# A change to a kernel

A Trainium2 kernel in Tile. Each change is traced through the code before it is run; then its result is given, and at the end why.

## The inputs

From the reference program:

~~~python
D_MODEL = 2048
BATCH = 1
SEQ = 512
DEPTH = 1
PLE_DIM = 256
RW_HEADS = 16
RW_HEAD_DIM = 64
RW_WIDTH = RW_HEADS * RW_HEAD_DIM
DECAY_LORA = 64
AAA_LORA = 64
FOX_HEADS = 16
FOX_HEAD_DIM = 64
FOX_WIDTH = FOX_HEADS * FOX_HEAD_DIM
Q_BLOCK = 128
NORM_EPS = 1e-6
GN_EPS = 64e-5
RW_COLS = 4 * RW_WIDTH + DECAY_LORA + AAA_LORA
FOX_COLS = 4 * FOX_WIDTH + FOX_HEADS
GATE_COLS = 2 * D_MODEL
N_IN = RW_COLS + FOX_COLS + GATE_COLS
kernel_name = 'hybrid_rwkv7_fox_gated_merge'
_first_inputs = setup_inputs
_narrow_inputs = setup_inputs
~~~

The reference program's inputs, by name, type and shape:

~~~text
x: float32 [1, 512, 2048]
p: float32 [1, 1, 512, 256]
norm_g: float32 [1, 2048]
w_in: float32 [1, 2048, 12432]
rw_shift_mu: float32 [1, 4224]
rw_w0: float32 [1, 1024]
rw_w_lora_up: float32 [1, 64, 1024]
rw_a0: float32 [1, 1024]
rw_a_lora_up: float32 [1, 64, 1024]
rw_k_k: float32 [1, 1024]
rw_k_a: float32 [1, 1024]
rw_r_k: float32 [1, 16, 64]
rw_ln_g: float32 [1, 1024]
rw_ln_b: float32 [1, 1024]
fox_b_f: float32 [1, 16]
w_up_rwkv: float32 [1, 1024, 2048]
w_up_fox: float32 [1, 1024, 2048]
w_out: float32 [1, 2048, 2048]
ple_proj: float32 [1, 256, 2048]
ple_gate_w: float32 [1, 2048, 2048]
ple_norm_g: float32 [1, 2048]
final_norm_g: float32 [2048]
~~~

## The kernel

This version passes the check below. Parts that the changes do not touch are left out, as marked.

~~~python
import math
from contextlib import ExitStack
import numpy as np
import concourse.bass as bass
import concourse.tile as tile
from concourse import mybir
from concourse.masks import make_identity
F32 = mybir.dt.float32
F32R = mybir.dt.float32r
AF = mybir.ActivationFunctionType
ALU = mybir.AluOpType
AX = mybir.AxisListType
PSUM = bass.MemoryType.PSUM
DRAM = bass.MemoryType.DRAM
P = 128
T = 512
D = 2048
KT = D // P
NPAIR = 8
NC = 8
C0 = math.exp(-0.5)
NORM_EPS = 1e-6
GN_EPS = 64e-5
NEG = -3.0e38
EARLY = 6
PC_NG, PC_PNG, PC_FNG = 0, 16, 32
PC_MU = 48
PC_W0, PC_A0, PC_KK, PC_KA, PC_RK = 81, 89, 97, 105, 113
PC_LNG, PC_LNB = 121, 137
PC_BF = 153
PC_N = 154
LAT = 1.0
class Tensor:
    def __init__(self, eng):
        self.eng, self.t = eng, 0.0
    def matmul(self, out, lhsT, rhs, start, stop):
        m, n = lhsT.free_size(), rhs.free_size()
        self.eng.matmul(out, lhsT, rhs, start=start, stop=stop)
        if rhs.dtype == F32R:
            self.t += max(m / 1.2, n / 2.4) + 3
        else:
            self.t += max(2 * m / 1.2, 4 * n / 2.4) + 6
    def transpose(self, out, in_, ident):
        self.eng.transpose(out, in_, ident)
        self.t += 110
class Streams:
    WAIT = "wait"
    def __init__(self, pe):
        self.pe, self.live = pe, []
    def spawn(self, gen):
        self.live.append([self.pe.t, gen])
    def drive(self, main):
        waiting = False
        while True:
# ... lines 55 to 65 left out
            try:
                waiting = next(main) == self.WAIT
            except StopIteration:
                break
        assert not self.live
def build(tc, a, out, dbg=None):
    nc = tc.nc
    ctx = ExitStack()
    dbg = dbg or {}
    v, s, g, dma = nc.vector, nc.scalar, nc.gpsimd, nc.sync
    pe = Tensor(nc.tensor)
    const = ctx.enter_context(tc.tile_pool(name="const", bufs=1))
    wp = ctx.enter_context(tc.tile_pool(name="wp", bufs=3))
    dr = ctx.enter_context(tc.tile_pool(name="dr", bufs=2, space=DRAM))
    act = ctx.enter_context(tc.tile_pool(name="act", bufs=32))
    psm = ctx.enter_context(tc.tile_pool(name="psm", bufs=2, space=PSUM))
    slabs = []
    AHEAD = 4
    made = [0]
    def plan(src, n, nk=KT, slab=8):
        ids = []
        for c in range(0, nk, slab):
            k = min(slab, nk - c)
            raw = [src[n, :, c * P : (c + k) * P], None]
            for j in range(0, k, 4):
                ids.append(len(slabs))
                slabs.append([raw, j, min(4, k - j), None])
        return ids
    def piece(i):
        while made[0] <= min(i + min(AHEAD, 1 + i), len(slabs) - 1):
            one = slabs[made[0]]
            raw, j, k, _ = one
            if raw[1] is None:
                w = raw[0].free_size()
                raw[1] = wp.tile([P, 1024], F32, tag="raw", bufs=2, name=f"raw{made[0]}")
                dma.dma_start(raw[1][:, :w], raw[0])
            n = k * P
            src = raw[1][:, j * P : j * P + n]
            hi = wp.tile([P, 512], F32R, tag="hi", bufs=5, name=f"hi{made[0]}")
            lo = wp.tile([P, 512], F32R, tag="lo", bufs=5, name=f"lo{made[0]}")
            s.copy(hi[:, :n], src)
            v.tensor_tensor(lo[:, :n], src, hi[:, :n].bitcast(F32), op=ALU.subtract)
            one[3] = (hi, lo)
            made[0] += 1
        return slabs[i][3]
    def step(ps, w, x, start, stop):
        pe.matmul(ps, w[0], x[0], start=start, stop=False)
        pe.matmul(ps, w[0], x[1], start=False, stop=False)
        pe.matmul(ps, w[1], x[0], start=False, stop=stop)
    def product(ps, ids, xs):
        n = len(xs)
        for kt in range(n):
            hi, lo = piece(ids[kt // 4])
            k = slice((kt % 4) * P, (kt % 4 + 1) * P)
            step(ps, (hi[:, k], lo[:, k]), xs[kt], kt == 0, kt == n - 1)
            yield
    def psmain(name):
        return psm.tile([P, T], F32, tag="main", name=name)
    w_lora, w_rw, w_fx, w_gate, w_up, w_out, w_pp, w_pg = [], {}, {}, {}, {}, [], [], []
    def lay_plan():
        first, second = plan(a["w_lora"], 0, slab=4), plan(a["w_mix"], 0, slab=4)
        slabs[:] = [slabs[i] for pair in zip(first, second) for i in pair]
        w_lora.extend(range(0, 8, 2))
        w_rw[0, 0] = range(1, 8, 2)
        for p in range(NPAIR):
            for i in range(4):
                if (p, i) != (0, 0):
                    w_rw[p, i] = plan(a["w_mix"], 8 * p + i)
            for i in range(4):
                w_fx[p, i] = plan(a["w_mix"], 8 * p + 4 + i)
        for n in range(KT + EARLY):
            if n < KT:
                w_gate[0, n] = plan(a["w_gate"], n)
            if n >= EARLY:
                w_up[0, n - EARLY] = plan(a["w_up_rw"], n - EARLY, 8)
        for n in range(KT):
            w_gate[1, n] = plan(a["w_gate"], KT + n)
            w_up[1, n] = plan(a["w_up_fox"], n, 8)
        for n in range(KT):
            w_out.append(plan(a["w_out"], n))
        for n in range(KT):
            if n % 4 == 0:
                w_pp.append(plan(a["w_pp"], n // 4, 8))
            w_pg.append(plan(a["w_pg"], n))
    lay_plan()
    pc = const.tile([P, PC_N], F32, name="pc")
    nc.scalar.dma_start(pc, a["pc"])
    ident = const.tile([P, P], F32, name="ident")
    make_identity(nc, ident)
    ones = const.tile([P, P], F32, name="ones")
    g.memset(ones, 1.0)
    bones = const.tile([P, P], F32, name="bones")
    g.memset(bones, 0.0)
    g.memset(bones[0:64, 0:64], 1.0)
    g.memset(bones[64:128, 64:128], 1.0)
    incl = const.tile([P, P], F32, name="incl")
    g.affine_select(out=incl, in_=ones, pattern=[[1, P]], compare_op=ALU.is_ge, fill=0.0, base=0, channel_multiplier=-1)
    sm = const.tile([P, P], F32, name="sm")
    for h in range(2):
        hs = slice(64 * h, 64 * h + 64)
        g.affine_select(out=sm[hs, 0:64], in_=ones[hs, 0:64], pattern=[[1, 64]], compare_op=ALU.is_gt, fill=0.0, base=0, channel_multiplier=-1)
        g.affine_select(out=sm[hs, 64:128], in_=ones[hs, 0:64], pattern=[[1, 64]], compare_op=ALU.is_ge, fill=0.0, base=0, channel_multiplier=-1)
    rmask = const.tile([P, NC, 64], F32, name="rmask")
    g.memset(rmask, 1.0)
    g.memset(rmask[:, :, 0:1], 0.0)
    ninit = const.tile([P, 8, 32], F32, name="ninit")
# ... lines 172 to 175 left out
    mhalf = const.tile([P, NC], F32, name="mhalf")
    g.memset(mhalf, -0.5)
    omu = const.tile([P, 33], F32, name="omu")
    v.tensor_scalar(omu, pc[:, PC_MU : PC_MU + 33], -1.0, 1.0, op0=ALU.mult, op1=ALU.add)
    hwa = const.tile([P, 16], F32, name="hwa")
    v.tensor_scalar(hwa, pc[:, PC_W0 : PC_W0 + 16], 0.5, None, op0=ALU.mult)
    omka = const.tile([P, 8], F32, name="omka")
    v.tensor_scalar(omka, pc[:, PC_KA : PC_KA + 8], -1.0, 1.0, op0=ALU.mult, op1=ALU.add)
    def rsqrt_mean(pool, ps, dst):
        m = pool.tile([P, T], F32, tag="sq", bufs=2, name="rs_m")
        y2 = pool.tile([P, T], F32, tag="sq", bufs=2, name="rs_y2")
        v.tensor_scalar(m, ps, 1.0 / D, NORM_EPS, op0=ALU.mult, op1=ALU.add)
        s.activation(dst, m, AF.Ln)
        s.activation(dst, dst, AF.Exp, scale=-0.5)
        v.tensor_tensor(y2, dst, dst, op=ALU.mult)
        v.tensor_tensor(y2, y2, m, op=ALU.mult)
        v.tensor_scalar(y2, y2, -0.5, 1.5, op0=ALU.mult, op1=ALU.add)
        v.tensor_tensor(dst, dst, y2, op=ALU.mult)
    rb = const.tile([P, T], F32, name="rb")
    la = const.tile([P, T], F32, name="la")
    lup = const.tile([P, 1024], F32, name="lup")
    cq = const.tile([P, 4, 16], F32, name="cq")
    cdr = dr.tile([16, T], F32, tag="cdr", bufs=1, name="cdr")
    ydr_rw = [dr.tile([P, T], F32, tag=f"yrw{p}", bufs=1, name=f"yrw{p}") for p in range(NPAIR)]
    ydr_fx = [dr.tile([P, T], F32, tag=f"yfx{p}", bufs=1, name=f"yfx{p}") for p in range(NPAIR)]
    sigp = ctx.enter_context(tc.tile_pool(name="sigp", bufs=2))
    mix = ExitStack()
    psx = mix.enter_context(tc.tile_pool(name="psx", bufs=1, space=PSUM))
    def shifted(pool, ps, mi, dst):
        zt = pool.tile([P, T + 1], F32, tag="zt", bufs=2, name=f"zt{mi}")
        g.memset(zt[:, 0:1], 0.0)
        v.tensor_tensor(zt[:, 1 : T + 1], ps, rb, op=ALU.mult)
        s.activation(dst, zt[:, 1 : T + 1], AF.Copy, scale=omu[:, mi : mi + 1])
        v.scalar_tensor_tensor(dst, zt[:, 0:T], pc[:, PC_MU + mi : PC_MU + mi + 1], dst, op0=ALU.mult, op1=ALU.add)
    xs = []
    small = {}
    def prelude():
        pre = ExitStack()
        xin = pre.enter_context(tc.tile_pool(name="xin", bufs=2))
        wf = xin.tile([P, 256], F32, bufs=1, name="wf")
        wfh = xin.tile([P, 256], F32R, bufs=1, name="wfh")
        wfl = xin.tile([P, 256], F32R, bufs=1, name="wfl")
# ... lines 218 to 221 left out
        acc = xin.tile([P, T], F32, bufs=1, name="acc")
        ps_l, ps_r = psmain("lora"), psmain("rw0_0")
        ps_f = psx.tile([P, T], F32, tag="A", bufs=2, name="fl")
        def load(kt):
            xt = xin.tile([P, T], F32, tag="xt", bufs=8, name=f"x{kt}")
            dma.dma_start(xt, a["xT"][kt])
            xh = act.tile([P, T], F32R, tag="b", name=f"xh{kt}")
            xl = act.tile([P, T], F32R, tag="b", name=f"xl{kt}")
# ... lines 230 to 235 left out
            else:
                sq = xin.tile([P, T], F32, tag="sq", bufs=2, name=f"sq{kt}")
                s.activation(sq, xt, AF.Square)
                g.tensor_tensor(acc, acc, sq, op=ALU.add)
        for kt in range(KT):
            while len(xs) <= min(kt + kt // 2, KT - 1):
                load(len(xs))
            if kt == 13:
                ps = psx.tile([P, T], F32, tag="A", bufs=2, name="ssq")
# ... lines 245 to 256 left out
        zf = sigp.tile([P, T], F32, tag="sg", bufs=2, name="zf")
# ... lines 258 to 261 left out
    def forget_gates():
        zf = small["zf"]
        yield 8000
        pt = psx.tile([P, 4, 16], F32, tag="A", bufs=2, name="zft")
        for i in range(4):
            pe.transpose(pt[:, i, :], zf[0:16, i * P : (i + 1) * P], ident[0:16, 0:16])
        u, e, q, w, lf = (const.tile([P, 4, 16], F32, name=f"fl_{n}") for n in "ueqwf")
        v.tensor_copy(u, pt)
        s.activation(e, u, AF.Abs)
        s.activation(e, e, AF.Exp, scale=-1.0)
        v.tensor_scalar(q, e, 2.0, None, op0=ALU.add)
        v.reciprocal(q, q)
        v.tensor_tensor(e, e, q, op=ALU.mult)
        v.tensor_tensor(q, e, e, op=ALU.mult)
        g.memset(w, 2.0 / 19)
        for n in range(17, 0, -2):
            v.tensor_tensor(w, w, q, op=ALU.mult)
            v.tensor_scalar(w, w, 2.0 / n, None, op0=ALU.add)
        v.tensor_tensor(w, w, e, op=ALU.mult)
        v.scalar_tensor_tensor(lf, u, 0.0, w, op0=ALU.min, op1=ALU.subtract)
        yield 11000
        pcq = psx.tile([P, 4, 16], F32, tag="A", bufs=2, name="pcq")
        for i in range(4):
            for j in range(i + 1):
                pe.matmul(pcq[:, i, :], incl if j == i else ones, lf[:, j, :], start=(j == 0), stop=(j == i))
        v.tensor_copy(cq, pcq)
        yield 1500
        pcr = psx.tile([16, T], F32, tag="A", bufs=2, name="pcr")
        for i in range(4):
            pe.transpose(pcr[:, i * P : (i + 1) * P], cq[:, i, :], ident)
        cr = sigp.tile([P, T], F32, tag="sg", bufs=2, name="cr")
        v.tensor_copy(cr[0:16], pcr)
        dma.dma_start(cdr, cr[0:16])
    def b2(name):
        return big.tile([P, T], F32, tag="b2", bufs=10, name=name)
    def b4(shape, name):
        return big.tile(shape, F32, tag="b4", bufs=8, name=name)
    def psa(shape, name):
        return psx.tile(shape, F32, tag="A", bufs=2, name=name)
    def c3(t):
        return t.rearrange("p (c t) -> p c t", t=64)
    def rw_mixer(p, r, k, vv, gg):
        col = lambda base: pc[:, base + p : base + p + 1]
        sg = b2(f"sg{p}")
        s.activation(sg, gg, AF.Tanh, scale=0.5)
        v.scalar_tensor_tensor(sg, sg, 1.0, gg, op0=ALU.add, op1=ALU.mult)
# ... lines 308 to 316 left out
        pw = big.tile([P, NC, 65], F32, tag="pw", bufs=1, name=f"pw{p}")
        g.memset(pw[:, :, 0:1], 1.0)
        s.activation(pw[:, :, 1:65], c3(lcs), AF.Exp, scale=-C0)
        s.activation(lcs, lcs, AF.Exp, scale=C0)
        ip = lcs
        pcs = big.tile([64, 2, NC, 1], F32, tag="pcs", bufs=2, name=f"pcs{p}")
# ... lines 323 to 326 left out
        s.activation(kr, k, AF.Copy, scale=col(PC_KK))
# ... lines 328 to 330 left out
        for c in range(NC):
            pe.matmul(pn[:, :, c], kr2[:, c * 64 : c * 64 + 64], bones[:, 0:128:64], start=True, stop=True)
        ns2 = big.tile([64, 2, NC, 1], F32, tag="ns2", bufs=2, name=f"ns2{p}")
        n2 = ns2.rearrange("p h c o -> p h (c o)")
# ... lines 335 to 344 left out
        v.tensor_tensor(bk[:, :, 0:64], c3(kr), c3(ip), op=ALU.mult)
        v.tensor_scalar(aa, aa, col(PC_KA), omka[:, p : p + 1], op0=ALU.mult, op1=ALU.add)
        v.tensor_tensor(k, k, aa, op=ALU.mult)
        v.tensor_tensor(bk[:, :, 64:128], c3(k), c3(ip), op=ALU.mult)
        v.scalar_tensor_tensor(r, r, col(PC_RK), k, op0=ALU.mult, op1=ALU.mult)
        yield 6000
        ps = psa([P, T], f"bo{p}")
        pe.matmul(ps, bones, r, start=True, stop=True)
        bv = b2(f"bv{p}")
        v.tensor_tensor(bv, ps, vv, op=ALU.mult)
        xst = b4([P, 2, NC, 64], f"xst{p}")
        xut = b4([P, 2, NC, 64], f"xut{p}")
        ps = psa([P, 4, 2, 64], f"vt{p}")
        for j in range(4):
            pe.transpose(ps[:, j], vv[:, j * P : (j + 1) * P], ident)
        for par in range(2):
            for dst in (xst, xut):
                s.copy(dst[64:128, :, par:NC:2, :].rearrange("p h j t -> p j h t"), ps[64 * par : 64 * par + 64])
        g.memset(xst[0:64, :, 0, :], 0.0)
        bkt = b4([P, NC, P], f"bkt{p}")
        for q in range(2):
            yield 1500
            ps = psa([P, 4, P], f"bkt{p}_{q}")
            for j in range(4):
                pe.transpose(ps[:, j], bk[:, 4 * q + j, :], ident)
            s.copy(bkt[:, 4 * q : 4 * q + 4, :], ps)
        ff = big.tile([P, 2, NC, P], F32, tag="ff", bufs=1, name=f"ff{p}")
        lt = b4([64, 2 * NC, 64], f"lt{p}")
        arb = b4([64, 2 * NC, 64], f"arb{p}")
        for h in range(2):
            hs = slice(64 * h, 64 * h + 64)
            s.copy(ff[0:64, h], ar[hs])
            for q in range(2):
                yield 1500
                ps = psa([P, 4, P], f"g{p}_{h}{q}")
                for j in range(4):
                    c = 4 * q + j
                    pe.matmul(ps[:, j], bk[hs, c, :], ar[hs, c, :], start=True, stop=True)
                cs = slice(8 * h + 4 * q, 8 * h + 4 * q + 4)
                v.tensor_tensor(lt[:, cs], ps[0:64, :, 0:64], ms[:, cs], op=ALU.mult)
                v.tensor_tensor(arb[:, cs], ps[0:64, :, 64:128],
# ... lines 386 to 388 left out
        ldr = dr.tile([32, 32, 32], F32, tag="ldr", name=f"ldr{p}")
        mdr = dr.tile([32, 32, 32], F32, tag="mdr", name=f"mdr{p}")
        for b in range(2):
            bs = slice(32 * b, 32 * b + 32)
            dma.dma_start(ldr[16 * b : 16 * b + 16].rearrange("c i t -> i c t"), lt[bs, :, bs])
        lr = b4([P, 32, 32], f"lr{p}")
        dma.dma_start(lr, ldr.unsqueeze(0).to_broadcast([4, 32, 32, 32]).rearrange("g q i t -> g q (i t)"))
        nn = big.tile([P, 8, 32], F32, tag="nn", bufs=1, name=f"nn{p}")
        tp = big.tile([P, 8, 32], F32, tag="tp", bufs=1, name=f"tp{p}")
        v.tensor_copy(nn, ninit)
        for j in range(31):
            m = 31 - j
            v.tensor_tensor(tp[:, :, 0:m], nn[:, :, j : j + 1].to_broadcast([P, 8, m]),
                            lr[:, j : j + 1, j + 1 : 32].to_broadcast([P, 8, m]), op=ALU.mult)
            v.tensor_tensor(nn[:, :, j + 1 : 32], nn[:, :, j + 1 : 32], tp[:, :, 0:m], op=ALU.add)
        dma.dma_start(mdr.rearrange("q (g r) t -> g q (r t)", r=8), nn.rearrange("p r t -> p (r t)"))
        mt = b4([64, 2 * NC, 64], f"mt{p}")
        g.memset(mt[32:64, :, 0:32], 0.0)
        for b in range(2):
            bs = slice(32 * b, 32 * b + 32)
            dma.dma_start(mt[bs, :, bs], mdr[16 * b : 16 * b + 16].rearrange("c i t -> i c t"))
        x3 = big.tile([64, 16, 32], F32, tag="x3", bufs=1, name=f"x3{p}")
        v.transpose(x3[0:32], mt[0:32, :, 0:32])
        yield 42000
        ps = psa([64, 16, 32], f"x3{p}")
        for i in range(16):
            pe.matmul(ps[32:64, i], lt[0:32, i, 32:64], x3[0:32, i, :], start=True, stop=True)
        s.copy(x3[32:64], ps[32:64])
        yield 1200
        ps = psa([32, 16, 32], f"x4{p}")
        for i in range(16):
            pe.matmul(ps[:, i], x3[32:64, i], mt[32:64, i, 32:64], start=True, stop=True)
        v.tensor_copy(mt[0:32, :, 32:64], ps)
        yield 1500
        py = psx.tile([P, NC, 64], F32, tag="Y", bufs=1, name=f"py{p}")
        for c in range(NC):
            pr = psx.tile([64, 2, 64], F32, tag="S", bufs=1, name=f"pr{p}_{c}")
            for h in range(2):
                pe.matmul(pr[:, h], ff[:, h, c, 0:64], xst[:, h, c, :], start=True, stop=True)
            for h in range(2):
                pe.matmul(py[64 * h : 64 * h + 64, c], ff[:, h, c, 64:128], xst[:, h, c, :], start=True, stop=False)
            rs = big.tile([64, 2, 64], F32, tag="rs", bufs=1, name=f"rs{p}_{c}")
            s.copy(rs, pr)
            yield 700
            pu = psx.tile([64, 2, 64], F32, tag="S", bufs=1, name=f"pu{p}_{c}")
            for h in range(2):
                pe.matmul(pu[:, h], mt[:, 8 * h + c, :], rs[:, h], start=True, stop=True)
            v.tensor_tensor(xut[0:64, :, c, :], pu, ns2[:, :, c, :].to_broadcast([64, 2, 64]), op=ALU.mult)
            yield 700
            for h in range(2):
                pe.matmul(py[64 * h : 64 * h + 64, c], arb[:, 8 * h + c, :], xut[0:64, h, c, :], start=False, stop=True)
            if c == NC - 1:
                break
            pS = psx.tile([64, 2, 64], F32, tag="S", bufs=1, name=f"ps{p}_{c}")
            for h in range(2):
                pe.matmul(pS[:, h], bkt[:, c, 64 * h : 64 * h + 64], xut[:, h, c, :], start=True, stop=True)
            st = big.tile([64, 2, 64], F32, tag="st", bufs=1, name=f"st{p}_{c}")
            v.tensor_tensor(st, pS, xst[0:64, :, c, :], op=ALU.add)
            v.tensor_tensor(xst[0:64, :, c + 1, :], st, pcs[:, :, c, :].to_broadcast([64, 2, 64]), op=ALU.mult)
            yield 1000
        mean = big.tile([P, NC, 1], F32, tag="mean", bufs=1, name=f"mean{p}")
        var = big.tile([P, NC], F32, tag="var", bufs=1, name=f"var{p}")
        rst = big.tile([P, NC, 1], F32, tag="rst", bufs=1, name=f"rst{p}")
        nt = big.tile([P, NC], F32, tag="nt", bufs=1, name=f"nt{p}")
        m1 = mean.rearrange("p c o -> p (c o)")
        r1 = rst.rearrange("p c o -> p (c o)")
        v.tensor_reduce(m1, py, axis=AX.X, op=ALU.add)
        v.tensor_scalar(m1, m1, 1.0 / 64, None, op0=ALU.mult)
        yc, sq = b2(f"yc{p}"), b2(f"ysq{p}")
        v.tensor_tensor(c3(yc), py, mean.to_broadcast([P, NC, 64]), op=ALU.subtract)
        s.activation(sq, yc, AF.Square)
        v.tensor_reduce(var, c3(sq), axis=AX.X, op=ALU.add)
        v.tensor_scalar(var, var, 1.0 / 64, GN_EPS, op0=ALU.mult, op1=ALU.add)
        g.tensor_tensor(r1, var, mhalf, op=ALU.pow)
        v.tensor_tensor(nt, r1, r1, op=ALU.mult)
        v.tensor_tensor(nt, nt, var, op=ALU.mult)
        v.tensor_scalar(nt, nt, -0.5, 1.5, op0=ALU.mult, op1=ALU.add)
        v.tensor_tensor(r1, r1, nt, op=ALU.mult)
        v.tensor_tensor(c3(yc), c3(yc), rst.to_broadcast([P, NC, 64]), op=ALU.mult)
        yield 8000
        ps = psa([P, 4, 2, 64], f"yt{p}")
# ... lines 470 to 479 left out
        v.scalar_tensor_tensor(yt, yt, 0.5, sg, op0=ALU.mult, op1=ALU.mult)
        dma.dma_start(ydr_rw[p], yt)
    def f2(name, bufs=None):
        return big.tile([P, T], F32, tag="f2", bufs=7, name=name)
    def psf(shape, name):
        return psx.tile(shape, F32, tag="F", bufs=1, name=name)
    def fox_mixer(p, q, k, vv, gg):
        sg = f2(f"fsg{p}")
        s.activation(sg, gg, AF.Tanh)
        v.scalar_tensor_tensor(sg, sg, 1.0, gg, op0=ALU.add, op1=ALU.mult)
        vt = f2(f"fvt{p}").rearrange("p (j d) -> p j d", d=P)
        yield 1000
        ps = psf([P, 4, P], f"fvt{p}")
# ... lines 493 to 495 left out
        po = psx.tile([P, T], F32, tag="O", bufs=1, name=f"po{p}")
        for h in range(2):
            hd = 2 * p + h
            hs = slice(64 * h, 64 * h + 64)
            cb = big.tile([P, T], F32, tag="cb", bufs=1, name=f"cb{hd}")
            dma.dma_start(cb, cdr[hd : hd + 1, :].to_broadcast([P, T]))
            yield 4000
            for i in range(4):
                n = (i + 1) * P
                dd = big.tile([P, T], F32, tag="dd", bufs=2, name=f"dd{hd}_{i}")
                g.tensor_scalar(dd[:, :n], cb[:, :n], -1.0, cq[:, i, hd : hd + 1], op0=ALU.mult, op1=ALU.add)
                g.affine_select(out=dd[:, n - P : n], in_=dd[:, n - P : n], pattern=[[-1, P]], compare_op=ALU.is_ge,
                                fill=NEG, base=0, channel_multiplier=1)
                nm = big.tile([P, 2], F32, tag="nm", bufs=4, name=f"nm{hd}_{i}")
                yield 1000
                lg = psf([P, T], f"lg{hd}_{i}")
                pe.matmul(lg[:, :n], q[hs, i * P : n], k[hs, 0:n], start=True, stop=True)
                v.tensor_tensor_reduce(dd[:, :n], lg[:, :n], dd[:, :n], -1.0, 3.4e38, op0=ALU.add, op1=ALU.min,
                                       accum_out=nm[:, 0:1])
                s.activation(dd[:, :n], dd[:, :n], AF.Exp, scale=-1.0, bias=nm[:, 0:1], accum_out=nm[:, 1:2])
                v.reciprocal(nm[:, 1:2], nm[:, 1:2])
                v.tensor_scalar(dd[:, :n], dd[:, :n], nm[:, 1:2], None, op0=ALU.mult)
                yield 2500
                ps = psf([P, 4, P], f"pT{hd}_{i}")
                for j in range(i + 1):
                    pe.transpose(ps[:, j], dd[:, j * P : (j + 1) * P], ident)
                pt = big.tile([P, 4, P], F32, tag="pt", bufs=2, name=f"pt{hd}_{i}")
                s.copy(pt[:, 0 : i + 1], ps[:, 0 : i + 1])
                yield 900
                for j in range(i + 1):
                    pe.matmul(po[hs, i * P : n], vt[:, j, hs], pt[:, j], start=(j == 0), stop=(j == i))
        y = f2(f"fy{p}")
        v.tensor_tensor(y, po, sg, op=ALU.mult)
        dma.dma_start(ydr_fx[p], y)
    def split(pool, src, name):
        hi = pool.tile([P, T], F32R, tag="b", name=f"{name}h")
        lo = pool.tile([P, T], F32R, tag="b", name=f"{name}l")
        s.copy(hi, src)
        v.tensor_tensor(lo, src, hi.bitcast(F32), op=ALU.subtract)
        return hi, lo
    def main():
        nonlocal big
        yield from prelude()
        big = mix.enter_context(tc.tile_pool(name="big", bufs=2))
        streams.spawn(forget_gates())
        for p in range(NPAIR):
            zs = []
# ... lines 543 to 553 left out
            for i in range(4):
# ... lines 555 to 561 left out
                zs.append(z)
            streams.spawn(fox_mixer(p, *zs))
        def gate(half, n, pool, tag, bufs):
            ps = psmain(f"gate{half}_{n}")
            yield from product(ps, w_gate[half, n], xs)
            sg = pool.tile([P, T], F32, tag=tag, bufs=bufs, name=f"gsg{half}_{n}")
            v.tensor_tensor(sg, ps, rb, op=ALU.mult)
            s.activation(sg, sg, AF.Sigmoid)
            sgs[half, n] = sg
        sgs, sdr = {}, []
        for n in range(EARLY):
            yield from gate(0, n, sigp, "sg", 2)
            sdr.append(dr.tile([P, T], F32, tag=f"sdr{n}", bufs=1, name=f"sdr{n}"))
            dma.dma_start(sdr[n], sgs[0, n])
        yield Streams.WAIT
        mix.close()
        if "y_rw" in dbg:
            for p in range(NPAIR):
                dma.dma_start(dbg["y_rw"][p], ydr_rw[p])
                dma.dma_start(dbg["y_fox"][p], ydr_fx[p])
        late = ctx.enter_context(tc.tile_pool(name="late", bufs=40))
        pss = ctx.enter_context(tc.tile_pool(name="pss", bufs=2, space=PSUM))
        def branch(half, ydr):
            ys = []
            for p in range(NPAIR):
                yt = late.tile([P, T], F32, tag="yin", bufs=2, name=f"yin{half}_{p}")
                dma.dma_start(yt, ydr[p])
                ys.append(split(late, yt, f"y{half}_{p}"))
            return ys
        merged = []
        ys = branch(0, ydr_rw)
        for n in range(EARLY, KT + EARLY):
            if n < KT:
                yield from gate(0, n, late, "b", 40)
            m = n - EARLY
            ps = psmain(f"up0_{m}")
            yield from product(ps, w_up[0, m], ys)
            if m < EARLY:
                sg = sigp.tile([P, T], F32, tag="sg", bufs=2, name=f"sgb{m}")
                dma.dma_start(sg, sdr[m])
            else:
                sg = sgs[0, m]
            mm = late.tile([P, T], F32, tag="b", name=f"m{m}")
            v.tensor_tensor(mm, ps, sg, op=ALU.mult)
            merged.append(mm)
        ys = branch(1, ydr_fx)
        ms = []
        for n in range(KT):
            yield from gate(1, n, sigp, "sg", 2)
            ps = psmain(f"up1_{n}")
            yield from product(ps, w_up[1, n], ys)
            sg = sgs[1, n]
            v.tensor_tensor(sg, ps, sg, op=ALU.mult)
            v.tensor_tensor(merged[n], merged[n], sg, op=ALU.add)
        if "merged" in dbg:
            for n in range(KT):
                dma.dma_start(dbg["merged"][n], merged[n])
        for n in range(KT):
            ms.append(split(act, merged[n], f"mg{n}"))
        x2d = [dr.tile([P, T], F32, tag=f"x2d{n}", bufs=1, name=f"x2d{n}") for n in range(KT)]
        acc = late.tile([P, T], F32, tag="acc", bufs=1, name="acc2")
        x3s, xg, pin = [], [], []
        def square_sum(acc, x, n):
            if n == 0:
                s.activation(acc, x, AF.Square)
                return
            sq = late.tile([P, T], F32, tag="sq", bufs=2, name=f"sq_{n}")
            s.activation(sq, x, AF.Square)
            g.tensor_tensor(acc, acc, sq, op=ALU.add)
        for n in range(KT):
            ps = psmain(f"wo{n}")
            yield from product(ps, w_out[n], ms)
            xr = late.tile([P, T], F32, tag="yin", bufs=2, name=f"xr{n}")
            dma.dma_start(xr, a["xT"][n])
            x2 = late.tile([P, T], F32, tag="b", name=f"x2_{n}")
            v.tensor_tensor(x2, ps, xr, op=ALU.add)
            gcol = pc[:, PC_PNG + n : PC_PNG + n + 1]
            hi = late.tile([P, T], F32R, tag="b", name=f"x2h{n}")
            lo = late.tile([P, T], F32R, tag="b", name=f"x2l{n}")
            s.activation(hi, x2, AF.Copy, scale=gcol)
            v.scalar_tensor_tensor(lo, x2, gcol, hi.bitcast(F32), op0=ALU.mult, op1=ALU.subtract)
            xg.append((hi, lo))
            square_sum(acc, x2, n)
            dma.dma_start(x2d[n], x2)
            if n == KT - 4:
                for i in range(2):
                    pr = late.tile([P, T], F32, tag="yin", bufs=2, name=f"pin{i}")
                    dma.dma_start(pr, a["pT"][i])
                    pin.append(split(late, pr, f"pin{i}"))
        def embedding(n):
            pp = pss.tile([P, T], F32, tag="s", name=f"pp{n}")
            hi, lo = piece(w_pp[n // 4][n % 4 // 2])
            for i in range(2):
                c = slice((n % 2 * 2 + i) * P, (n % 2 * 2 + i + 1) * P)
                step(pp, (hi[:, c], lo[:, c]), pin[i], i == 0, i == 1)
            return pp
        root = late.tile([P, 3, 4], F32, tag="root", bufs=1, name="root")
        g.memset(root, 1.0)
        rb2 = late.tile([P, T], F32, tag="rbx", bufs=1, name="rb2")
        acc3 = late.tile([P, T], F32, tag="acc3", bufs=1, name="acc3")
        pps = []
        for n in range(KT):
            x3 = act.tile([P, T], F32, tag="b", name=f"x3_{n}")
            dma.dma_start(x3, x2d[n])
            if n % 2 == 0:
                pps += [embedding(n), embedding(n + 1)]
            ps = psmain(f"pg{n}")
            yield from product(ps, w_pg[n], xg)
            if n == 0:
                pq = pss.tile([P, T], F32, tag="q", bufs=1, name="ssq2")
                pe.matmul(pq, ones, acc, start=True, stop=True)
                rsqrt_mean(late, pq, rb2)
            sg = sigp.tile([P, T], F32, tag="sg", bufs=2, name=f"psg{n}")
            v.tensor_tensor(sg, ps, rb2, op=ALU.mult)
            s.activation(sg, sg, AF.Sigmoid)
            if n == KT - 1:
                s.activation(root[:, 0, 0:1], root[:, 0, 0:1], AF.Ln)
            v.tensor_tensor(sg, pps[n], sg, op=ALU.mult)
            v.tensor_tensor(x3, x3, sg, op=ALU.add)
            if n < KT - 1:
                square_sum(acc3, x3, n)
            else:
                sq = late.tile([P, T], F32, tag="sq", bufs=2, name="sq_last")
                s.activation(sq, x3, AF.Square)
            s.activation(x3, x3, AF.Copy, scale=pc[:, PC_FNG + n : PC_FNG + n + 1])
            x3s.append(x3)
        pq = pss.tile([P, 2, 4], F32, tag="q", bufs=1, name="ssq3")
        for j, x in enumerate((acc3, sq)):
            for i in range(4):
                pe.matmul(pq[:, j, i : i + 1], x[:, i * P : (i + 1) * P], ones[:, 0:1], start=True, stop=True)
        m, r, w = root[:, 0], root[:, 1], root[:, 2]
        v.tensor_scalar(m, pq[:, 0], 1.0 / D, NORM_EPS, op0=ALU.mult, op1=ALU.add)
        v.scalar_tensor_tensor(m, pq[:, 1], 1.0 / D, m, op0=ALU.mult, op1=ALU.add)
        s.activation(r, m, AF.Ln)
        s.activation(r, r, AF.Exp, scale=-0.5)
        v.tensor_tensor(w, r, r, op=ALU.mult)
        v.tensor_tensor(w, w, m, op=ALU.mult)
        v.tensor_scalar(w, w, -0.5, 1.5, op0=ALU.mult, op1=ALU.add)
        v.tensor_tensor(r, r, w, op=ALU.mult)
        dg = late.tile([P, 4, P], F32, tag="rbx", bufs=1, name="dg")
        pb = pss.tile([P, 4, P], F32, tag="q", bufs=1, name="pb")
        for i in range(4):
            v.tensor_scalar(dg[:, i], ident, r[:, i : i + 1], None, op0=ALU.mult)
            pe.matmul(pb[:, i], ones, dg[:, i], start=True, stop=True)
        rb3 = late.tile([P, T], F32, tag="yin", bufs=2, name="rb3")
        s.copy(rb3, pb.rearrange("p i t -> p (i t)"))
        for n in range(KT):
            (g if n % 3 == 1 else v).tensor_tensor(x3s[n], x3s[n], rb3, op=ALU.mult)
            dma.dma_start(out[n], x3s[n])
        yield
    big = None
    streams = Streams(pe)
    with tc.manual_schedule(engines={mybir.EngineType.PE}):
        streams.drive(main())
    ctx.close()
def _tiles(w):
    k, n = w.shape
    return np.ascontiguousarray(w.reshape(k // P, P, n // P, P).transpose(2, 1, 0, 3)).reshape(n // P, P, k)
def _cols(x):
    return np.asarray(x).reshape(-1, P).T
def layout(i):
    f = {k: np.asarray(x) for k, x in i.items()}
# ... lines 724 to 726 left out
    for p in range(NPAIR):
        mix += [rw[:, j * 1024 + p * P : j * 1024 + (p + 1) * P] for j in range(4)]
        mix += [fx[:, j * 1024 + p * P : j * 1024 + (p + 1) * P] for j in range(4)]
    pc = np.zeros((P, PC_N), np.float32)
    def put(c, x):
        x = _cols(x)
        pc[:, c : c + x.shape[1]] = x
# ... lines 734 to 756 left out
        "w_pg": _tiles(f["ple_gate_w"][0]),
        "w_pp": _tiles(f["ple_proj"][0]).reshape(4, 4, P, 2 * P).transpose(0, 2, 1, 3).reshape(4, P, 8 * P),
    }
def kernel(**inputs):
# ... lines 761 to 764 left out
    for name, x in layout(inputs).items():
        x = np.ascontiguousarray(x)
        arrays[f"in_{name}"] = x
        aps[name] = nc.dram_tensor(f"in_{name}", x.shape, mybir.dt.from_np(x.dtype), kind="ExternalInput").ap()
    out = nc.dram_tensor("out_T", (KT, P, T), F32, kind="ExternalOutput").ap()
# ... lines 770 to 775 left out
~~~

## The check

Each version is built for the chip and then run in the instruction-level simulator with its race detector on. The run must end, and the outputs must be finite and agree with the reference within bounds. A version can fail by a data race, a semaphore race, a deadlock, NaN or inf, wrong values, a read of memory that it has not written, or a refusal by the build. The simulator fills memory that was never written with NaN and refuses most reads of bytes that still belong to an earlier tile. Tile gives a tile its slot at its first write; tiles of one tag take their slots in the order in which the code first writes them, while other ready work may be reordered; a deadlock over slots is found when the kernel is built.

## Change 1, to the kernel above

~~~diff
--- before.py
+++ after.py
@@ -22,6 +22,7 @@
 NORM_EPS = 1e-6
 GN_EPS = 64e-5
 NEG = -3.0e38
+LAST = 3
 EARLY = 6
 PC_NG, PC_PNG, PC_FNG = 0, 16, 32
 PC_MU = 48
@@ -112,8 +113,10 @@
         pe.matmul(ps, w[0], x[0], start=start, stop=False)
         pe.matmul(ps, w[0], x[1], start=False, stop=False)
         pe.matmul(ps, w[1], x[0], start=False, stop=stop)
-    def product(ps, ids, xs):
+    def product(ps, ids, xs, ts=slice(0, T)):
         n = len(xs)
+        if ts != slice(0, T):
+            xs = [(x[0][:, ts], x[1][:, ts]) for x in xs]
         for kt in range(n):
             hi, lo = piece(ids[kt // 4])
             k = slice((kt % 4) * P, (kt % 4 + 1) * P)
@@ -146,7 +149,11 @@
         for n in range(KT):
             if n % 4 == 0:
                 w_pp.append(plan(a["w_pp"], n // 4, 8))
-            w_pg.append(plan(a["w_pg"], n))
+            if n < KT - LAST:
+                w_pg.append(plan(a["w_pg"], n))
+        for half in range(2):
+            for n in range(KT - LAST, KT):
+                w_pg.append(plan(a["w_pg"], n))
     lay_plan()
     pc = const.tile([P, PC_N], F32, name="pc")
     nc.scalar.dma_start(pc, a["pc"])
@@ -279,7 +286,7 @@
             v.tensor_scalar(w, w, 2.0 / n, None, op0=ALU.add)
         v.tensor_tensor(w, w, e, op=ALU.mult)
         v.scalar_tensor_tensor(lf, u, 0.0, w, op0=ALU.min, op1=ALU.subtract)
-        yield 11000
+        yield 12000
         pcq = psx.tile([P, 4, 16], F32, tag="A", bufs=2, name="pcq")
         for i in range(4):
             for j in range(i + 1):
@@ -347,7 +354,7 @@
         v.tensor_tensor(k, k, aa, op=ALU.mult)
         v.tensor_tensor(bk[:, :, 64:128], c3(k), c3(ip), op=ALU.mult)
         v.scalar_tensor_tensor(r, r, col(PC_RK), k, op0=ALU.mult, op1=ALU.mult)
-        yield 6000
+        yield 9000
         ps = psa([P, T], f"bo{p}")
         pe.matmul(ps, bones, r, start=True, stop=True)
         bv = b2(f"bv{p}")
@@ -396,7 +403,10 @@
         nn = big.tile([P, 8, 32], F32, tag="nn", bufs=1, name=f"nn{p}")
         tp = big.tile([P, 8, 32], F32, tag="tp", bufs=1, name=f"tp{p}")
         v.tensor_copy(nn, ninit)
+        yield 12000
         for j in range(31):
+            if j % 4 == 3:
+                yield 1800
             m = 31 - j
             v.tensor_tensor(tp[:, :, 0:m], nn[:, :, j : j + 1].to_broadcast([P, 8, m]),
                             lr[:, j : j + 1, j + 1 : 32].to_broadcast([P, 8, m]), op=ALU.mult)
@@ -409,7 +419,7 @@
             dma.dma_start(mt[bs, :, bs], mdr[16 * b : 16 * b + 16].rearrange("c i t -> i c t"))
         x3 = big.tile([64, 16, 32], F32, tag="x3", bufs=1, name=f"x3{p}")
         v.transpose(x3[0:32], mt[0:32, :, 0:32])
-        yield 42000
+        yield 8500
         ps = psa([64, 16, 32], f"x3{p}")
         for i in range(16):
             pe.matmul(ps[32:64, i], lt[0:32, i, 32:64], x3[0:32, i, :], start=True, stop=True)
@@ -429,12 +439,12 @@
                 pe.matmul(py[64 * h : 64 * h + 64, c], ff[:, h, c, 64:128], xst[:, h, c, :], start=True, stop=False)
             rs = big.tile([64, 2, 64], F32, tag="rs", bufs=1, name=f"rs{p}_{c}")
             s.copy(rs, pr)
-            yield 700
+            yield 900
             pu = psx.tile([64, 2, 64], F32, tag="S", bufs=1, name=f"pu{p}_{c}")
             for h in range(2):
                 pe.matmul(pu[:, h], mt[:, 8 * h + c, :], rs[:, h], start=True, stop=True)
             v.tensor_tensor(xut[0:64, :, c, :], pu, ns2[:, :, c, :].to_broadcast([64, 2, 64]), op=ALU.mult)
-            yield 700
+            yield 900
             for h in range(2):
                 pe.matmul(py[64 * h : 64 * h + 64, c], arb[:, 8 * h + c, :], xut[0:64, h, c, :], start=False, stop=True)
             if c == NC - 1:
@@ -445,7 +455,7 @@
             st = big.tile([64, 2, 64], F32, tag="st", bufs=1, name=f"st{p}_{c}")
             v.tensor_tensor(st, pS, xst[0:64, :, c, :], op=ALU.add)
             v.tensor_tensor(xst[0:64, :, c + 1, :], st, pcs[:, :, c, :].to_broadcast([64, 2, 64]), op=ALU.mult)
-            yield 1000
+            yield 1300
         mean = big.tile([P, NC, 1], F32, tag="mean", bufs=1, name=f"mean{p}")
         var = big.tile([P, NC], F32, tag="var", bufs=1, name=f"var{p}")
         rst = big.tile([P, NC, 1], F32, tag="rst", bufs=1, name=f"rst{p}")
@@ -515,13 +525,13 @@
                 s.activation(dd[:, :n], dd[:, :n], AF.Exp, scale=-1.0, bias=nm[:, 0:1], accum_out=nm[:, 1:2])
                 v.reciprocal(nm[:, 1:2], nm[:, 1:2])
                 v.tensor_scalar(dd[:, :n], dd[:, :n], nm[:, 1:2], None, op0=ALU.mult)
-                yield 2500
+                yield 4500
                 ps = psf([P, 4, P], f"pT{hd}_{i}")
                 for j in range(i + 1):
                     pe.transpose(ps[:, j], dd[:, j * P : (j + 1) * P], ident)
                 pt = big.tile([P, 4, P], F32, tag="pt", bufs=2, name=f"pt{hd}_{i}")
                 s.copy(pt[:, 0 : i + 1], ps[:, 0 : i + 1])
-                yield 900
+                yield 1100
                 for j in range(i + 1):
                     pe.matmul(po[hs, i * P : n], vt[:, j, hs], pt[:, j], start=(j == 0), stop=(j == i))
         y = f2(f"fy{p}")
@@ -579,7 +589,7 @@
             for p in range(NPAIR):
                 dma.dma_start(dbg["y_rw"][p], ydr_rw[p])
                 dma.dma_start(dbg["y_fox"][p], ydr_fx[p])
-        late = ctx.enter_context(tc.tile_pool(name="late", bufs=40))
+        late = ctx.enter_context(tc.tile_pool(name="late", bufs=39))
         pss = ctx.enter_context(tc.tile_pool(name="pss", bufs=2, space=PSUM))
         def branch(half, ydr):
             ys = []
@@ -589,13 +599,13 @@
                 ys.append(split(late, yt, f"y{half}_{p}"))
             return ys
         merged = []
-        ys = branch(0, ydr_rw)
+        y0 = branch(0, ydr_rw)
         for n in range(EARLY, KT + EARLY):
             if n < KT:
-                yield from gate(0, n, late, "b", 40)
+                yield from gate(0, n, late, "b", 39)
             m = n - EARLY
             ps = psmain(f"up0_{m}")
-            yield from product(ps, w_up[0, m], ys)
+            yield from product(ps, w_up[0, m], y0)
             if m < EARLY:
                 sg = sigp.tile([P, T], F32, tag="sg", bufs=2, name=f"sgb{m}")
                 dma.dma_start(sg, sdr[m])
@@ -604,12 +614,12 @@
             mm = late.tile([P, T], F32, tag="b", name=f"m{m}")
             v.tensor_tensor(mm, ps, sg, op=ALU.mult)
             merged.append(mm)
-        ys = branch(1, ydr_fx)
         ms = []
+        y1 = branch(1, ydr_fx)
         for n in range(KT):
             yield from gate(1, n, sigp, "sg", 2)
             ps = psmain(f"up1_{n}")
-            yield from product(ps, w_up[1, n], ys)
+            yield from product(ps, w_up[1, n], y1)
             sg = sgs[1, n]
             v.tensor_tensor(sg, ps, sg, op=ALU.mult)
             v.tensor_tensor(merged[n], merged[n], sg, op=ALU.add)
@@ -620,7 +630,7 @@
             ms.append(split(act, merged[n], f"mg{n}"))
         x2d = [dr.tile([P, T], F32, tag=f"x2d{n}", bufs=1, name=f"x2d{n}") for n in range(KT)]
         acc = late.tile([P, T], F32, tag="acc", bufs=1, name="acc2")
-        x3s, xg, pin = [], [], []
+        xg, pin = [], []
         def square_sum(acc, x, n):
             if n == 0:
                 s.activation(acc, x, AF.Square)
@@ -649,7 +659,7 @@
                     dma.dma_start(pr, a["pT"][i])
                     pin.append(split(late, pr, f"pin{i}"))
         def embedding(n):
-            pp = pss.tile([P, T], F32, tag="s", name=f"pp{n}")
+            pp = pss.tile([P, T], F32, tag="s", bufs=5, name=f"pp{n}")
             hi, lo = piece(w_pp[n // 4][n % 4 // 2])
             for i in range(2):
                 c = slice((n % 2 * 2 + i) * P, (n % 2 * 2 + i + 1) * P)
@@ -658,57 +668,79 @@
         root = late.tile([P, 3, 4], F32, tag="root", bufs=1, name="root")
         g.memset(root, 1.0)
         rb2 = late.tile([P, T], F32, tag="rbx", bufs=1, name="rb2")
-        acc3 = late.tile([P, T], F32, tag="acc3", bufs=1, name="acc3")
-        pps = []
+        acc3 = late.tile([P, T], F32, tag="acc", bufs=1, name="acc3")
+        accs = [acc3[:, 0:256], acc3[:, 256:512]]
+        x3s, pps = [], []
         for n in range(KT):
-            x3 = act.tile([P, T], F32, tag="b", name=f"x3_{n}")
-            dma.dma_start(x3, x2d[n])
-            if n % 2 == 0:
-                pps += [embedding(n), embedding(n + 1)]
-            ps = psmain(f"pg{n}")
-            yield from product(ps, w_pg[n], xg)
+            x3s.append(act.tile([P, T], F32, tag="b", name=f"x3_{n}"))
+            dma.dma_start(x3s[n], x2d[n])
+        def square_half(h, x, n):
+            sq = accs[h]
+            if n > 0:
+                sq = late.tile([P, 256], F32, tag="sq3", bufs=3, name=f"sq3_{n}_{h}")
+            s.activation(sq, x, AF.Square)
+            if 0 < n < KT - 1:
+                g.tensor_tensor(accs[h], accs[h], sq, op=ALU.add)
+            return sq
+        def ple(n, ids, ts):
+            w = ts.stop - ts.start
+            ps = psmain(f"pg{n}_{ts.start}")
+            yield from product(ps[:, :w], ids, xg, ts)
             if n == 0:
                 pq = pss.tile([P, T], F32, tag="q", bufs=1, name="ssq2")
                 pe.matmul(pq, ones, acc, start=True, stop=True)
                 rsqrt_mean(late, pq, rb2)
-            sg = sigp.tile([P, T], F32, tag="sg", bufs=2, name=f"psg{n}")
-            v.tensor_tensor(sg, ps, rb2, op=ALU.mult)
-            s.activation(sg, sg, AF.Sigmoid)
+            sg = sigp.tile([P, T], F32, tag="sg", bufs=2, name=f"psg{n}_{ts.start}")
+            x = x3s[n][:, ts]
+            v.tensor_tensor(sg[:, :w], ps[:, :w], rb2[:, ts], op=ALU.mult)
+            s.activation(sg[:, :w], sg[:, :w], AF.Sigmoid)
             if n == KT - 1:
                 s.activation(root[:, 0, 0:1], root[:, 0, 0:1], AF.Ln)
-            v.tensor_tensor(sg, pps[n], sg, op=ALU.mult)
-            v.tensor_tensor(x3, x3, sg, op=ALU.add)
-            if n < KT - 1:
-                square_sum(acc3, x3, n)
-            else:
-                sq = late.tile([P, T], F32, tag="sq", bufs=2, name="sq_last")
-                s.activation(sq, x3, AF.Square)
-            s.activation(x3, x3, AF.Copy, scale=pc[:, PC_FNG + n : PC_FNG + n + 1])
-            x3s.append(x3)
-        pq = pss.tile([P, 2, 4], F32, tag="q", bufs=1, name="ssq3")
-        for j, x in enumerate((acc3, sq)):
-            for i in range(4):
-                pe.matmul(pq[:, j, i : i + 1], x[:, i * P : (i + 1) * P], ones[:, 0:1], start=True, stop=True)
-        m, r, w = root[:, 0], root[:, 1], root[:, 2]
-        v.tensor_scalar(m, pq[:, 0], 1.0 / D, NORM_EPS, op0=ALU.mult, op1=ALU.add)
-        v.scalar_tensor_tensor(m, pq[:, 1], 1.0 / D, m, op0=ALU.mult, op1=ALU.add)
-        s.activation(r, m, AF.Ln)
-        s.activation(r, r, AF.Exp, scale=-0.5)
-        v.tensor_tensor(w, r, r, op=ALU.mult)
-        v.tensor_tensor(w, w, m, op=ALU.mult)
-        v.tensor_scalar(w, w, -0.5, 1.5, op0=ALU.mult, op1=ALU.add)
-        v.tensor_tensor(r, r, w, op=ALU.mult)
-        dg = late.tile([P, 4, P], F32, tag="rbx", bufs=1, name="dg")
-        pb = pss.tile([P, 4, P], F32, tag="q", bufs=1, name="pb")
-        for i in range(4):
-            v.tensor_scalar(dg[:, i], ident, r[:, i : i + 1], None, op0=ALU.mult)
-            pe.matmul(pb[:, i], ones, dg[:, i], start=True, stop=True)
-        rb3 = late.tile([P, T], F32, tag="yin", bufs=2, name="rb3")
-        s.copy(rb3, pb.rearrange("p i t -> p (i t)"))
-        for n in range(KT):
-            (g if n % 3 == 1 else v).tensor_tensor(x3s[n], x3s[n], rb3, op=ALU.mult)
-            dma.dma_start(out[n], x3s[n])
-        yield
+            v.tensor_tensor(sg[:, :w], pps[n][:, ts], sg[:, :w], op=ALU.mult)
+            v.tensor_tensor(x, x, sg[:, :w], op=ALU.add)
+            for h in range(2):
+                if ts.start <= 256 * h < ts.stop:
+                    small["sq", h] = square_half(h, x3s[n][:, 256 * h : 256 * h + 256], n)
+            s.activation(x, x, AF.Copy, scale=pc[:, PC_FNG + n : PC_FNG + n + 1])
+        def final(h):
+            pq = pss.tile([P, 2, 2], F32, tag="q", bufs=1, name=f"ssq3{h}")
+            for j, x in enumerate((accs[h], small["sq", h])):
+                for i in range(2):
+                    pe.matmul(pq[:, j, i : i + 1], x[:, i * P : (i + 1) * P], ones[:, 0:1], start=True, stop=True)
+            m, r, w = (root[:, i, 2 * h : 2 * h + 2] for i in range(3))
+            v.tensor_scalar(m, pq[:, 0], 1.0 / D, NORM_EPS, op0=ALU.mult, op1=ALU.add)
+            v.scalar_tensor_tensor(m, pq[:, 1], 1.0 / D, m, op0=ALU.mult, op1=ALU.add)
+            s.activation(r, m, AF.Ln)
+            s.activation(r, r, AF.Exp, scale=-0.5)
+            v.tensor_tensor(w, r, r, op=ALU.mult)
+            v.tensor_tensor(w, w, m, op=ALU.mult)
+            v.tensor_scalar(w, w, -0.5, 1.5, op0=ALU.mult, op1=ALU.add)
+            v.tensor_tensor(r, r, w, op=ALU.mult)
+            dg = late.tile([P, 2, P], F32, tag="dg", bufs=1, name=f"dg{h}")
+            for i in range(2):
+                v.tensor_scalar(dg[:, i], ident, r[:, i : i + 1], None, op0=ALU.mult)
+            yield 5000
+            pb = pss.tile([P, 2, P], F32, tag="q", bufs=1, name=f"pb{h}")
+            for i in range(2):
+                pe.matmul(pb[:, i], ones, dg[:, i], start=True, stop=True)
+            rb3 = late.tile([P, T], F32, tag="yin", bufs=2, name=f"rb3{h}")[:, 0:256]
+            s.copy(rb3, pb.rearrange("p i t -> p (i t)"))
+            for n in range(KT):
+                x = x3s[n][:, 256 * h : 256 * h + 256]
+                (g if n % 3 == 1 else v).tensor_tensor(x, x, rb3, op=ALU.mult)
+                dma.dma_start(out[n, :, 256 * h : 256 * h + 256], x)
+        def last_norm(h):
+            yield 3000 if h == 0 else 0
+            yield from final(h)
+        for n in range(KT - LAST):
+            if n % 4 == 0:
+                pps += [embedding(n + i) for i in range(4)]
+            yield from ple(n, w_pg[n], slice(0, T))
+        for h in range(2):
+            for i in range(LAST):
+                yield from ple(KT - LAST + i, w_pg[KT - LAST + h * LAST + i], slice(256 * h, 256 * h + 256))
+            streams.spawn(last_norm(h))
+        yield Streams.WAIT
     big = None
     streams = Streams(pe)
     with tc.manual_schedule(engines={mybir.EngineType.PE}):
~~~

### Trace

1. The diff, in order.
 - `LAST = 3` is new. `product` gains `ts` and slices `xs`.
 - `lay_plan` plans `w_pg` once for n = 0..12, then 13, 14, 15 twice.
 - Yields change in `forget_gates`, `rw_mixer` and `fox_mixer`. `rw_mixer` also gains `yield 12000` and `yield 1800` around the 31-trip loop over `nn` and `tp`.
 - `late` goes from 40 to 39 slots. `ys` becomes `y0` and `y1`.
 - PSUM tag "s" goes from 2 to 5 banks. `acc3` moves to tag "acc". `dg` leaves "rbx" for a tag of its own. Tag "sq3" is new.
 - All 16 `x3` loads move ahead of the loop.
 - The tail becomes `ple`, `final` and `last_norm`, with halves of 256 columns, and ends in `Streams.WAIT`.

2. Slicing in `product`. For the last three n, `ts` is `slice(0, 256)` or `slice(256, 512)`, and `ps[:, :w]` is 256 wide. Each F32R matmul is then [128,128] by [128,256], inside one bank. `start` falls on kt 0 and `stop` on kt 15, as for a full product. `rhs.dtype` is now read from an access pattern, which `lf[:, j, :]` already exercised. This is legal.

3. Plan order against use order. The plan gives pp0, pg0..3, pp1, pg4..7, pp2, pg8..11, pp3, pg12, then 13, 14, 15, 13, 14, 15. The loop calls `embedding` for four n at n = 0, 4, 8, 12, with piece indices 0, 0, 1, 1, and then `w_pg[n]`. The use order equals the plan order. `w_pg` has 13 + 6 = 19 entries, and the largest index is 13 + 3 + 2 = 18. `piece(i)` keeps i..i+4 made, five tiles for `bufs=5`. The indices close.

4. PSUM banks. `psm` has 2. `pss` has "s" 5 and "q" 1. The sum is 8, and `psx` (A 2, Y, S, F, O) closed before. The Trainium skill's PSUM page gives 8 banks of 2 KiB, and [128,512] F32 is one bank. It just fits.

5. Do five "s" slots block the in-order PE? At n = 4, pp4 takes the fifth slot, and pp5..pp7 need pp0..pp2 released. Their last readers are `v.tensor_tensor(sg[:, :w], pps[n][:, ts], ...)` in `ple(0)` to `ple(2)`, whose products are earlier on PE. At n = 12, pp12..pp15 enter, four live of five, and pp13..pp15 stay to the end. There is no cycle.

6. Do 39 slots of `late` "b" suffice? A strict rotation would put m13 on the slot of the first `y0` tile, which `up0_15` still reads. The passing code rules rotation out: 13 trips of x2, hi, lo fill 39 of 40 slots, so hi13 would rotate onto hi0, which lives to the last `pg`. Slots therefore come from those free.
 Live counts: `y0` 16, plus at n = 15 seven gates and m0..m9, makes 33. At the end of the up0 loop there are 16 + 16 and a gate. `y1` then replaces `y0`: 32 with `merged`. In the wo loop, xg 32 + pin 4 + x2 1 makes 37. All are at most 39.

7. SBUF space. "b" gives back 2 KiB and the old "acc3" tag 2 KiB. "sq3" adds 3 KiB and "dg" 1 KiB. The net is zero, so space is unchanged.

8. `acc3` on the slot of `acc`. Its first write is `s.activation(sq, x, AF.Square)` with n = 0, inside `ple(0)`. The last reader of `acc` is `pe.matmul(pq, ones, acc, ...)`, earlier in that same `ple(0)`. The release precedes the claim. `accs` are views made before the first write, as `m1 = mean.rearrange(...)` is. Both halves are written at n = 0, since `0 <= 256*h < 512` holds for h = 0 and 1.

9. x3 loads up front. `act` has 32 slots, all held by `ms` until wo 15. The 16 loads wait for that product. Pieces for wo 15 were emitted earlier, and `x2d[n]` stores precede them too. Nothing wo 15 needs sits behind those loads.

10. Sums and scaling. `square_half` adds on GpSimd for n = 1..14. n = 15 stays in its own tile, kept in `small["sq", h]`. `final` sums `accs[h]` and that tile, so all 16 terms enter once. The square reads x before the in-place Copy with the gain column. GpSimd operands are all in SBUF. In half 1, `sq3_15_0` may still be held; two other slots serve 13, 14 and 15 in turn.

11. The warm-up Ln now runs twice: `s.activation(root[:, 0, 0:1], root[:, 0, 0:1], AF.Ln)` under `n == KT - 1`. In half 0, Ln(1) = 0 lands in that column. Would half 1 take Ln(0), minus infinity?
 `last_norm(0)` is spawned before half 1 and waits 3000. A half-width matmul counts 107 + 3 = 110, a kt step 330, so about ten kt steps pass, within the first half-1 product of 16. `final(0)` then writes `m` over columns 0:2, a positive mean square plus eps, and emits every read of `m` before `yield 5000`.
 The second warm-up comes at the end of the third product, about 15800 in. It reads a positive value, writes a finite one, and nobody reads it afterwards. `drive` is partly left out, but `product` yields each kt and spawned streams rely on that already. `final(1)` uses columns 2:4, untouched by the warm-up.

12. "q" with one bank: ssq2, ssq30, pb0 (about 8000 into half 1), ssq31, pb1. Each earlier tile's readers are emitted before the next claim. pb0 precedes `last_norm(1)`, spawned at about 15800. Column matmuls each with `start=True` in one bank do not accumulate further, and the skill says `first_mm` clears bits, not data.

13. Overlap of `final(0)` with half 1. `final(0)` multiplies and stores columns 0:256 of every x3; half 1 writes 256:512. `out[n, :, 256*h : ...]` is likewise disjoint. `rb3` is written in 256 columns and read in those. `sg` is written and read in `:w` only. `dg` for h = 1 waits for pb0's reads. No unwritten byte is read.

14. The end. `yield Streams.WAIT` drains `last_norm(1)` as it drained the mixers before `mix.close()`, so `assert not self.live` should hold.

15. Mixer yields. Could two `rw_mixer` streams overlap on `bufs=1` tags more than before? Printed yields of one pair summed 6000 + 9000 + 42000 + 2700 + 18200 + 8000 = 85900. Now they sum 9000 + 9000 + 33100 + 2700 + 23500 + 8000 = 85300. Eight more yields overshoot by some hundreds of ns each. Main alone spends 8·16·3·216 = 83000 per pair before stream work. The tail meets the next pair at about the same place.
 `fox_mixer` rises by 8 × 2200 = 17600, to about 62000 plus overshoot, still under one period, so "O" and "F" are not claimed by two pairs. `cdr` is emitted near 21500, before fox 0. Which z tiles take "b2" and "f2" is in left-out lines, so a slot cycle there cannot be fully excluded.

16. Weighing. The riskiest new access is the second Ln on `root[:, 0, 0:1]`, closed by `final(0)` having written a positive `m` there first. The remaining doubt is a slot deadlock from the retimed mixers, for which the printed sums give no ground. The forecast is a pass.

Verdict before the run: it passes the check (chance of passing: 82 in 100).

### Result

The version passed the check.

## Why change 1 passed

A near version deadlocked:

~~~text
DeadlockException: Deadlock detected!
Tile y1_3l_11645 (needed by I-11647, InstTensorTensor from kernel.py::544) is waiting for a slot of tag 'b' of pool 'late' (bufs=39); all of that tag's slots are held by gsg0_13_11220, gsg0_14_11329, gsg0_15_11438, m0_10485, m10_11513, m11_11550, m12_11587, m1_10596, m2_10707, m3_10818, m4_10929, m5_11040, m6_11149, m7_11258, m8_11367, m9_11476, y0_0h_10330, y0_0l_10331, y0_1h_10336, y0_1l_10337, y0_2h_10342, y0_2l_10343, y0_3h_10348, y0_3l_10349, y0_4h_10354, y0_4l_10355, y0_5h_10360, y0_5l_10361, y0_6h_10366, y0_6l_10367, y0_7h_10372, y0_7l_10373, y1_0h_11626, y1_0l_11627, y1_1h_11632, y1_1l [cut]
[cut]
~~~

From that version to this one:

~~~diff
--- before.py
+++ after.py
@@ -600,5 +600,5 @@
             return ys
         merged = []
-        y0, y1 = branch(0, ydr_rw), None
+        y0 = branch(0, ydr_rw)
         for n in range(EARLY, KT + EARLY):
             if n < KT:
@@ -607,6 +607,4 @@
             ps = psmain(f"up0_{m}")
             yield from product(ps, w_up[0, m], y0)
-            if m == KT - 3:
-                y1 = branch(1, ydr_fx)
             if m < EARLY:
                 sg = sigp.tile([P, T], F32, tag="sg", bufs=2, name=f"sgb{m}")
@@ -618,4 +616,5 @@
             merged.append(mm)
         ms = []
+        y1 = branch(1, ydr_fx)
         for n in range(KT):
             yield from gate(1, n, sigp, "sg", 2)
@@ -661,5 +660,5 @@
                     pin.append(split(late, pr, f"pin{i}"))
         def embedding(n):
-            pp = pss.tile([P, T], F32, tag="s", bufs=4, name=f"pp{n}")
+            pp = pss.tile([P, T], F32, tag="s", bufs=5, name=f"pp{n}")
             hi, lo = piece(w_pp[n // 4][n % 4 // 2])
             for i in range(2):
@@ -688,4 +687,8 @@
             ps = psmain(f"pg{n}_{ts.start}")
             yield from product(ps[:, :w], ids, xg, ts)
+            if n == 0:
+                pq = pss.tile([P, T], F32, tag="q", bufs=1, name="ssq2")
+                pe.matmul(pq, ones, acc, start=True, stop=True)
+                rsqrt_mean(late, pq, rb2)
             sg = sigp.tile([P, T], F32, tag="sg", bufs=2, name=f"psg{n}_{ts.start}")
             x = x3s[n][:, ts]
@@ -731,13 +734,7 @@
             yield from final(h)
         for n in range(KT - LAST):
-            if n % 2 == 0:
-                pps += [embedding(n), embedding(n + 1)]
+            if n % 4 == 0:
+                pps += [embedding(n + i) for i in range(4)]
             yield from ple(n, w_pg[n], slice(0, T))
-            if n == 0:
-                pq = pss.tile([P, T], F32, tag="q", bufs=1, name="ssq2")
-                pe.matmul(pq, ones, acc, start=True, stop=True)
-                rsqrt_mean(late, pq, rb2)
-        while len(pps) < KT:
-            pps.append(embedding(len(pps)))
         for h in range(2):
             for i in range(LAST):
~~~

The place that the message names is tag "b" of `late`, cut to 39 slots. `y1 = branch(1, ydr_fx)` writes sixteen tiles there, and it stands after the up0 loop. By then every reader of `y0` and the first write of every `merged` tile has been emitted. Sixteen `merged` tiles remain, `y0`'s sixteen come free once up0_15 has run, and 16 + 16 = 32 fits.

The near version called `branch(1, ydr_fx)` inside the loop under `if m == KT - 3:`, at m = 13 and before `m13` is written. Held then are sixteen `y0` tiles, gates 13 to 15 (three) and m0 to m12 (thirteen), together 32. Seven slots remain. They take y1_0h to y1_3h, so `y1_3l` waits, exactly the tile named in the message. `y0` is still needed by up0_14 and up0_15.

Likely closing of the cycle: m13 comes after y1_3l in the same tag, up0_13's PSUM tile is freed only by m13, and up0_15 needs that one of the two "main" slots. The rest of the message is cut.

The deciding rule, that one tag's tiles are first written in code order and a write waits for a free slot, comes from the stated check and the message.

On a chip. No chip run of this version is shown, and a pass in the simulator leaves that open.

The trace in hindsight. Step 6 decided it: its counts of 33, then 32 with `y1` replacing `y0`, then 37, recount correctly against 39.

One aside in step 6 is false: "hi13 would rotate onto hi0". The four `pin` tiles are written at n = 12, so 43 tiles precede x2_13. hi13 is the 45th and, over 40 slots, would meet the 5th, hi1; hi0 would be met by pin1's high tile. The conclusion drawn there survives.

Steps 14 and 15 leaned on left-out lines of `drive` and on the unprinted z tiles. The pass settles the doubt about a slot deadlock from the retimed mixers, in the build and simulator only.

To carry over. When a load of many tiles is placed near a loop that still reads an equally large set in the same tag, count the tag's live tiles at that exact trip, and check whether the reads that free slots come before or after the new writes in the code.
